# A change to a kernel

A Trainium2 kernel in raw Bass. Each change is traced through the code before it is run; then its result is given, and at the end why.

## The inputs

From the reference program:

~~~python
D_MODEL = 1024
BATCH = 1
SEQ = 256
DEPTH = 2
GRID_W = 64
CTX_LEN = 256
CHUNK = 128
Q_BLOCK = 128
RET_HEADS = 4
RET_DK = 32
RET_DV = 64
GLA_HEADS = 4
GLA_DK = 32
GLA_DV = 64
GLA_LOWRANK = 16
GLA_TAU = 16.0
DIFF_HEADS = 4
DIFF_DH = 64
ROPE_BASE = 10000.0
D_MIX = RET_HEADS * RET_DV + GLA_HEADS * GLA_DV + 2 * DIFF_HEADS * DIFF_DH
IN_WIDTHS = (RET_HEADS * RET_DK, RET_HEADS * RET_DK, RET_HEADS * RET_DV, RET_HEADS * RET_DV,
             GLA_HEADS * GLA_DK, GLA_HEADS * GLA_DK, GLA_HEADS * GLA_DV, GLA_HEADS * GLA_DV, GLA_LOWRANK,
             2 * DIFF_HEADS * DIFF_DH, 2 * DIFF_HEADS * DIFF_DH, 2 * DIFF_HEADS * DIFF_DH)
N_IN = 3088
N_EXPERTS = 64
TOP_K = 6
N_GROUPS = 8
TOPK_GROUPS = 4
D_EXPERT = 256
D_SHARED = 256
ROUTED_SCALE = 2.5
MOE_BLOCK = 128
EPS = 1e-6
kernel_name = 'hybrid_ret_gla_diffattn_moe_dit_block'
_drawn_inputs = setup_inputs
def setup_inputs(seed: int = 0) -> dict:
    key = jax.random.key(seed)
    ks = jax.random.split(key, 32)
    f32 = jnp.float32
    L, D = DEPTH, D_MODEL
    nrm = lambda k, shape, s: jax.random.normal(k, shape, f32) * s
    gamma = 1.0 - 2.0 ** (-5.0 - jnp.arange(RET_HEADS, dtype=f32))
    ret_logit0 = jnp.log(gamma) - jnp.log1p(-gamma)
    return {
        'x': nrm(ks[0], (BATCH, SEQ, D), 1.0),
        'c': nrm(ks[1], (BATCH, D), 1.0),
        'ctx': nrm(ks[2], (BATCH, CTX_LEN, D), 1.0),
        'c_ctx': nrm(ks[3], (D,), 1.0),
        'w_mod': nrm(ks[4], (L, D, 6 * D), 0.5 * D ** -0.5),
        'b_mod': nrm(ks[5], (L, 6 * D), 0.01),
        'g_pre_mix': 1.0 + nrm(ks[6], (L, D), 0.05),
        'g_post_mix': 1.0 + nrm(ks[7], (L, D), 0.05),
        'g_pre_ffn': 1.0 + nrm(ks[8], (L, D), 0.05),
        'g_post_ffn': 1.0 + nrm(ks[9], (L, D), 0.05),
        'w_in': nrm(ks[10], (L, D, N_IN), D ** -0.5),
        'w_out': nrm(ks[11], (L, D_MIX, D), D_MIX ** -0.5),
        'ret_decay_logit': ret_logit0[None, None, :] + nrm(ks[12], (L, 2, RET_HEADS), 0.1),
        'gla_w_gate': nrm(ks[13], (L, 2, GLA_LOWRANK, GLA_HEADS * GLA_DK), GLA_LOWRANK ** -0.5),
        'gla_b_gate': nrm(ks[14], (L, 2, GLA_HEADS * GLA_DK), 0.1),
        'gla_norm_g': 1.0 + nrm(ks[15], (L, GLA_DV), 0.05),
        'diff_lambda': nrm(ks[16], (L, 4, DIFF_DH), 0.1),
        'diff_norm_g': 1.0 + nrm(ks[17], (L, 2 * DIFF_DH), 0.05),
        'w_router': nrm(ks[18], (L, D, N_EXPERTS), D ** -0.5),
        'router_bias': nrm(ks[19], (L, N_EXPERTS), 0.01),
        'w_exp_gate': nrm(ks[20], (L, N_EXPERTS, D, D_EXPERT), D ** -0.5),
        'w_exp_up': nrm(ks[21], (L, N_EXPERTS, D, D_EXPERT), D ** -0.5),
        'w_exp_down': nrm(ks[22], (L, N_EXPERTS, D_EXPERT, D), D_EXPERT ** -0.5),
        'w_sh_gate': nrm(ks[23], (L, D, D_SHARED), D ** -0.5),
        'w_sh_up': nrm(ks[24], (L, D, D_SHARED), D ** -0.5),
        'w_sh_down': nrm(ks[25], (L, D_SHARED, D), D_SHARED ** -0.5),
    }
def setup_inputs(seed=0):
    import zlib
    import numpy as np
    out = dict(_drawn_inputs(seed))
    spreads = {}
    factors = {}
    for name, (base, spread) in spreads.items():
        noise = np.random.default_rng([zlib.crc32(name.encode()), seed]).standard_normal(out[name].shape)
        drawn = base * np.exp(spread * noise) if base else spread * noise
        out[name] = __import__('jax').numpy.asarray(drawn.astype(out[name].dtype))
    for name, factor in factors.items():
        out[name] = (out[name] * factor).astype(out[name].dtype)
    return out
~~~

## The kernel

This version passes the check below. Parts that the changes do not touch are left out, as marked.

~~~python
import math
from contextlib import ExitStack
import numpy as np
import concourse.bass as bass
from concourse import mybir
D = 1024
P = 128
KO = D // P
DEPTH = 2
SEQ = 256
CTX = 256
TOK = SEQ + CTX
TILES = TOK // P
# ... lines 14 to 20 left out
LOWRANK = 16
SLOTS = 64
SLOTW = 3 * KO * DE
NSLOT = 4
# ... lines 25 to 31 left out
IN_LOADS = ((0, 768), (768, 768), (1536, 528), (2064, 512), (2576, 512))
# ... lines 33 to 45 left out
        quarter, half = dh // 4, dh // 2
        dd = i % dh
        which, w = dd // half, dd % half
# ... lines 49 to 88 left out
COFF, _at = {}, 0
for _k, _v in CONSTS.items():
    COFF[_k] = (_at, _v.shape[1])
    _at += _v.shape[1]
CWIDTH = _at
def hybrid_block(nc, x, c, ctx, c_ctx, w_mod, b_mod, g_pre_mix, g_post_mix, g_pre_ffn, g_post_ffn,
# ... lines 95 to 101 left out
    def sem(name):
        if name not in sems:
            sems[name] = stack.enter_context(nc.semaphore(name))
        return sems[name]
    def sb(name, width, dt=f32, parts=P):
        return stack.enter_context(nc.sbuf_tensor(name, [parts, width], dt))
    def nt_of(l):
        return TILES if l < DEPTH - 1 else 2
    with stack:
# ... lines 111 to 113 left out
        qkreg = sb("qkreg", SLOTW)
        vreg = sb("vreg", SLOTW)
        areg = sb("areg", SLOTW)
        tmp = sb("tmp", 4096)
# ... lines 118 to 123 left out
        glag = sb("glag", DEPTH * 64)
        diffg = sb("diffg", DEPTH * 128)
# ... lines 126 to 132 left out
        st = sb("st", 384)
        glrT = areg[0:LOWRANK + 1, 6144 - TOK:6144]
# ... lines 135 to 143 left out
        eps = sb("eps", 1)
# ... lines 145 to 148 left out
        ident = const("ident")
        h2d = [nc.dram_tensor(f"h2_rows{l}", (nt_of(l) * P, D), f32).ap() for l in range(DEPTH)]
        yd = [nc.dram_tensor(f"expert_rows{l}", ((NE + extra_blocks(nt_of(l) * P)) * SLOTS, D), f32).ap()
              for l in range(DEPTH)]
        xgb = [hreg[:, i * D:(i + 1) * D] for i in range(2)]
        xTb = [hreg[:, (2 + i) * D:(3 + i) * D] for i in range(2)]
# ... lines 155 to 161 stand in the diff
        mixT = areg[:, 0:TILES * D].rearrange("p (k t) -> p k t", k=KO)
        slot = [wreg[:, 0:SLOTW], wreg[:, SLOTW:2 * SLOTW], qkreg[:, :], vreg[:, :]]
        qk = qkreg[:, :].rearrange("p (n t) -> p n t", t=TOK)
        RQ, RK, GQ, GK, DQ, DK = 0, 1, 2, 3, 4, 8
        vv = vreg[:, :].rearrange("p (n t w) -> p n t w", n=3, w=512)
        bc = qkreg[:, :].rearrange("p (v s d) -> p v s d", v=3, d=D)
        vec = vecs[:, :].rearrange("p (l n k) -> p l n k", l=DEPTH, k=KO)
        mods = modc[:, :].rearrange("p (l j k s) -> p l j k s", l=DEPTH, j=6, s=2)
        modb = [tmp[:, 3072 + i * P:3072 + (i + 1) * P] for i in range(2)]
        SH1, SC1, GT1, SH2, SC2, GT2 = range(6)
# ... lines 172 to 189 left out
        def bank_of(pe, key, pool="g"):
            b = pools[pool][turn[pool] % len(pools[pool])]
            turn[pool] += 1
            where[key] = (b, uses[b])
            if uses[b]:
                pe.wait_ge(free[b], uses[b])
            uses[b] += 1
            return bank[b]
        def done(ins, key):
            ins.then_inc(full[where[key][0]], 1)
        def product(eng, key):
            b, n = where[key]
            eng.wait_ge(full[b], n + 1)
            return bank[b]
        def release(ins, key):
            ins.then_inc(free[where[key][0]], 1)
        def taken(eng, key):
            b, n = where[key]
            eng.wait_ge(free[b], n + 1)
        def ge(eng, s, v):
            if not (isinstance(v, int) and v <= 0):
                eng.wait_ge(s, v)
        class Chain:
            def __init__(self, eng, name):
                self.eng, self.s, self.n = eng, sem(name), 0
            def __call__(self, ins):
                self.n += 1
                ins.then_inc(self.s, 1)
                self.eng.wait_ge(self.s, self.n)
# ... lines 219 to 221 left out
            def wait(self):
                if self.n:
                    self.eng.wait_ge(self.s, self.n)
        BOOT_LOADS = 26
        def boot(eng):
            eng.wait_ge(sem("boot_loaded"), 16 * BOOT_LOADS)
        def static_loads(l):
            return [("mod", n, i) for n in ([0] if l == 0 else []) for i in range(12)] + \
# ... lines 230 to 247 stand in the diff
            return (0, 1) if l < DEPTH - 1 else (0,)
        def x_ready(eng, l, t):
            if l == 0:
                boot(eng)
            else:
                eng.wait_ge(sem(f"x_done{l - 1}"), t + 1)
        @block.tensor
        def _(pe):
            mm, tr = nc.tensor.matmul, nc.tensor.transpose
            pe.wait_ge(sem("cond_done"), 1)
            for l in range(DEPTH):
                nt = nt_of(l)
                ntok = nt * P
                mcol = mods[:, l]
# ... lines 262 to 278 left out
                if l == 0:
                    for i in range(12):
                        mod_rows(0, 0, i)
                        if i == 0:
                            boot(pe)
# ... lines 284 to 300 stand in the diff
                        last = mm(b[0:n, 0:cols], w[:, k, col:col + n], hT[:, k, 0:cols], start=(k == 0), stop=(k == KO - 1))
                    done(last, key)
                def project(w, col, t, key, cols=512):
                    b = bank_of(pe, key)
                    for k in range(KO):
# ... lines 306 to 322 stand in the diff
                            rope(RK)
                    elif i == 2:
                        project_T(w, 0, LOWRANK, ("glr", l))
# ... lines 326 to 338 left out
                pe.wait_ge(sem(f"ones_row{l}"), 16)
# ... lines 340 to 446 left out
                def diff_scores(t, h):
                    k0 = 0 if t < 2 else SEQ
                    for m in range(2):
                        b = bank_of(pe, ("ds", l, t, h, m))
# ... lines 451 to 456 stand in the diff
                    if h == 0:
                        bank_of(pe, ("do", l, t), "l")
                    ob = bank[where[("do", l, t)][0]]
# ... lines 460 to 472 left out
                for u, (t, h) in enumerate(units):
# ... lines 474 to 480 left out
                    done(last, ("wt", l, u))
                    if l + 1 < DEPTH and u < 12:
# ... lines 483 to 499 stand in the diff
                        for i in range(4):
                            last = mm(b[:, i * P:(i + 1) * P], mcol[:, j, half * 4 + i, s:s + 1].to_broadcast([P, P]),
                                      ident, start=True, stop=True)
                        done(last, key + (half,))
# ... lines 504 to 512 stand in the diff
                    for half in range(2):
                        b = bank_of(pe, ("t3", l, t, half))
                        hv = tmp[:, (t % 2) * D:(t % 2 + 1) * D].rearrange("p (n k) -> p n k", k=KO)
                        for i in range(4):
# ... lines 517 to 528 stand in the diff
                    taken(pe, ("t3", l, t, 0))
                    taken(pe, ("t3", l, t, 1))
# ... lines 531 to 649 left out
        def _(sp):
# ... lines 651 to 655 left out
            sp.dma_start(cr[:, 0, :], c[0].rearrange("(p k) -> p k", k=KO)).then_inc(sem("cond_loaded"), 16)
            sp.dma_start(cr[:, 1, :], c_ctx.rearrange("(p k) -> p k", k=KO)).then_inc(sem("cond_loaded"), 16)
            def boot_loads():
# ... lines 659 to 673 left out
                    load(retl[:, l * 8:(l + 1) * 8], ret_decay_logit[l].rearrange("a b -> (a b)").partition_broadcast(P))
                load(hreg[:, 0:len(LEVELS) * P], level_masks)
# ... lines 676 to 689 stand in the diff
                    elif kind == "in":
                        col, width = IN_LOADS[i]
                        sp.dma_start(to[:, 0:KO * width].rearrange("p (k n) -> p k n", k=KO),
                                     w_in[l].rearrange("(p k) n -> p k n", k=KO)[:, :, col:col + width]).then_inc(s, 16)
# ... lines 694 to 696 left out
                    else:
                        for dst, src in ((to[:, 0:2048], w_sh_gate[l].rearrange("(p k) n -> p (k n)", k=KO)),
# ... lines 699 to 705 stand in the diff
                        sp.dma_start(slot[j][:, at:at + 2048], w[l, bass.ds(e, 1)].rearrange("o (p k) n -> p (o k n)", k=KO))\
                            .then_inc(sem(f"we{l}_{j}_loaded"), 16)
                    sp.dma_start(slot[j][:, 4096:6144].rearrange("p (m n) -> p m n", m=2), w_exp_down[l, bass.ds(e, 1)].rearrange("o (m p) n -> p (o m) n", m=2))\
                        .then_inc(sem(f"we{l}_{j}_loaded"), 16)
                product(sp, ("m", l, 1, nt - 1))
                expert(0, 0)
                sp.wait_ge(sem(f"h2_{l}"), nt)
# ... lines 713 to 717 left out
                with sp.Fori(1, HAND) as g:
                    for j in range(NSLOT):
                        sp.wait_ge(sem(f"down{l}"), (g - 1) * NSLOT + j + 1)
                        expert(g * NSLOT + j, j)
                sp.wait_ge(sem(f"routed{l}"), 1)
# ... lines 723 to 732 left out
            sp.wait_ge(sem("stored"), 32)
        @block.scalar
        def _(act):
            A = nc.scalar.activation
            chain = Chain(act, "act_chain")
# ... lines 738 to 744 left out
            A(lamt[:, 4:8], lamt[:, 0:4], ACT.Exp).then_inc(sem("boot_exps"), 1)
            act.wait_ge(sem("boot_ready"), 1)
            for l in range(DEPTH):
# ... lines 748 to 750 left out
                def copy(out_, in_, key, scale=1.0, func=ACT.Copy):
                    release(A(out_, in_, func, scale=scale), key)
                def root_mean_square(src, junk, s, name):
# ... lines 754 to 769 stand in the diff
                        b = product(act, key)
# ... lines 771 to 789 stand in the diff
                for n in range(4):
# ... lines 791 to 803 stand in the diff
                for v in list(range(NL)) + ["x"]:
                    n = NL if v == "x" else v
# ... lines 806 to 814 left out
                for h in range(4):
# ... lines 816 to 822 left out
                    A(E4[:, 3, :], dist, ACT.Exp, scale=nlb, bias=c256b).then_inc(sem(f"ret_E{l}"), 1)
# ... lines 824 to 826 left out
                def exps(u):
# ... lines 828 to 831 left out
                    for m in range(2):
                        key = ("ds", l, t, h, m)
                        act.wait_ge(sem(f"diff_max{l}"), u + 1)
                        last = A(tmp[:, (u % 2) * 1024 + m * 512:(u % 2) * 1024 + m * 512 + nk], product(act, key)[:, 0:nk],
                                 ACT.Exp, scale=DIFF_SCALE, bias=st[:, 64 + 8 * u + m:65 + 8 * u + m],
                                 accum_out=st[:, 66 + 8 * u + m:67 + 8 * u + m])
# ... lines 838 to 843 stand in the diff
                        exps(u + 1)
                    nk = TOK if t < 2 else CTX
                    key = ("wt", l, u)
                    b = product(act, key)
                    if u >= 2:
                        if units[u - 2][1] == 3:
                            product(act, ("do", l, units[u - 2][0]))
# ... lines 851 to 878 stand in the diff
                        copy(dst.rearrange("p (n k) -> p k n", k=KO)[:, half * 4:half * 4 + 4, :],
                             product(act, k)[:, :].rearrange("p (k n) -> p k n", k=4), k)
# ... lines 881 to 885 left out
                for v, j in enumerate((GT1, SC2, SH2)):
# ... lines 887 to 892 stand in the diff
                    taken(act, ("m", l, 0, t))
# ... lines 894 to 916 left out
                def gate(b, j):
                    act.wait_ge(sem(f"gate_up{l}"), b + 1)
                    ge(act, sem(f"hidden{l}"), b - 1)
                    A(silub[j % 2], bank[2 + j % 2][:, 0:P], ACT.Silu).then_inc(sem(f"gated{l}"), 1)
                def store(b, j):
                    ge(act, sem(f"y_out{l}"), b + 1)
                    for half in range(2):
                        act.dma_start(yd[l][bass.ds(b * SLOTS, SLOTS), half * 512:(half + 1) * 512],
                                      yb[j][half * SLOTS:(half + 1) * SLOTS, :]).then_inc(sem(f"y_stored{l}_{j}"), 16)
# ... lines 926 to 937 left out
                store(ng * NSLOT - 1, NSLOT - 1)
# ... lines 939 to 947 stand in the diff
            TT, TS, STT = V.tensor_tensor, V.tensor_scalar, V.scalar_tensor_tensor
            link = Chain(dve, "dve_chain")
            def total(out_, in_):
                return V.tensor_reduce(out_, in_, AX.X, ALU.add)
            V.memset(cond[:, :], 0.0).then_inc(sem("cond_padded"), 1)
            V.memset(eps[:, :], EPS)
            V.memset(areg[:, 0:512], 0.0).then_inc(sem("zeroed"), 1)
# ... lines 955 to 961 left out
            total(lamt[:, 0:4], prod4).then_inc(sem("boot_sums"), 1)
# ... lines 963 to 965 left out
            lnz = small[:, 0:16].rearrange("p (l a h) -> p l a h", l=DEPTH, a=2)
# ... lines 967 to 975 left out
            V.tensor_copy(lamt[:, 12:13], lamt[:, 8:9]).then_inc(sem("boot_ready"), 1)
            for l in range(DEPTH):
                nt = nt_of(l)
# ... lines 979 to 985 stand in the diff
                        product(dve, ("t1", l, t - 2, 1))
                    TS(tmp[:, (t % 2) * D:(t % 2 + 1) * D], Xt[:, t, :], st[:, 32 + t:33 + t], None, ALU.mult)\
                        .then_inc(sem(f"xn1_{l}"), 1)
# ... lines 989 to 1002 left out
                def mod_gains(n):
                    for i in range(12):
                        taken(dve, ("modt", n, i))
                    for j, g in ((SC1, 0), (GT1, 1), (SC2, 2), (GT2, 3)):
# ... lines 1007 to 1023 stand in the diff
                    part = tmp[:, 2048 + 256 * (i % 2):2304 + 256 * (i % 2)]
                    c_, s_ = (const("cos_r"), const("sin_r")) if n < 4 else (const("cos_d"), const("sin_d"))
                    release(TT(part, b[:, 0:SEQ], s_, ALU.mult), key)
                    link(TT(qk[:, n, 0:SEQ], qk[:, n, 0:SEQ], c_, ALU.mult))
                    taken(dve, key)
# ... lines 1029 to 1037 stand in the diff
                for h in range(4):
                    key = ("gs", l, "d", h)
# ... lines 1040 to 1088 left out
                for h in range(4):
# ... lines 1090 to 1098 left out
                    V.tensor_copy(lamt[:, 13:14], lamt[:, 8:9]).then_inc(sem(f"ret_D{l}"), 1)
# ... lines 1100 to 1109 left out
                def maxima(u):
# ... lines 1111 to 1113 left out
                    for m in range(2):
                        b = product(dve, ("ds", l, t, h, m))
# ... lines 1116 to 1121 stand in the diff
                        maxima(u + 1)
                    if l + 1 < DEPTH and 1 <= u <= 12:
# ... lines 1124 to 1131 left out
                    link(TS(st[:, o + 7:o + 8], st[:, o + 7:o + 8], lamt[:, 8 + l:9 + l], None, ALU.mult))
                    p0 = tmp[:, (u % 2) * 1024:(u % 2) * 1024 + nk]
# ... lines 1134 to 1162 stand in the diff
                        taken(dve, ("bc", l, j, s, 1))
                for t in range(nt):
# ... lines 1165 to 1168 left out
                    TT(Xt[:, t, :], Xt[:, t, :], mix[:, t, :], ALU.add).then_inc(sem(f"x_mid{l}"), 1)
# ... lines 1170 to 1176 left out
                    TT(h2, h2, bc[:, 2, s, :], ALU.add).then_inc(sem(f"h2_{l}"), 1)
# ... lines 1178 to 1310 left out
                def hidden_T(b, j):
                    ge(dve, sem(f"hidT{l}"), b + 1)
                    ge(dve, sem(f"down{l}"), b - 1)
                    V.tensor_copy(hidTb[j % 2], bank[4 + j % 2][:, 0:P]).then_inc(sem(f"hidT_copied{l}"), 1)
                def y_out(b, g, j):
                    ge(dve, sem(f"down{l}"), b + 1)
                    ge(dve, sem(f"y_stored{l}_{j}"), g * 32)
                    V.tensor_copy(yb[j], bank[6 + j % 2][:, :]).then_inc(sem(f"y_out{l}"), 1)
# ... lines 1319 to 1330 left out
                group(0)
                with dve.Fori(1, ng) as g:
# ... lines 1333 to 1338 stand in the diff
                    for k in range(TOPK):
                        i = t * TOPK + k
                        dve.wait_ge(sem(f"back{l}_{i % NBACK}"), 16 * (i // NBACK + 1))
# ... lines 1342 to 1357 stand in the diff
            pool.wait_ge(sem("zeroed"), 1)
            pool.wait_ge(sem("modded0"), 1)
            for l in range(DEPTH):
                n = extra_blocks(nt_of(l) * P) * SLOTS // P
                pool.dma_start(yd[l][NE * SLOTS:, :].rearrange("(p n) (h a) -> p (n h) a", p=P, h=2),
                               areg[:, 0:512].unsqueeze(1).to_broadcast([P, 2 * n, 512])).then_inc(sem("cleared"), 16)
# ... lines 1364 to 1417 left out
~~~

## The check

Each version is built for the chip and then run in the instruction-level simulator with its race detector on. The run must end, and the outputs must be finite and agree with the reference within bounds. A version can fail by a data race, a semaphore race, a deadlock, NaN or inf, wrong values, a read of memory that it has not written, or a refusal by the build. The simulator fills memory that was never written with NaN and refuses most reads of bytes that still belong to an earlier tile.

## Change 1, to the kernel above

~~~diff
--- before.py
+++ after.py
@@ -155,7 +155,7 @@
         yb = [tmp[:, i * 512:(i + 1) * 512] for i in range(NSLOT)]
         silub, hidb, hidTb = ([tmp[:, at + i * P:at + (i + 1) * P] for i in range(2)] for at in (2048, 2304, 2560))
         NBACK = 8
-        backb = [(vreg[:, i * D:(i + 1) * D] if i < 6 else qkreg[:, (i - 4) * D:(i - 3) * D]) for i in range(NBACK)]
+        backb = [(vreg if i < 4 else qkreg)[:, (2 + i % 4) * D:(3 + i % 4) * D] for i in range(NBACK)]
         Xt = X[:, :].rearrange("p (t d) -> p t d", t=TILES)
         hT = hreg[:, :].rearrange("p (k t) -> p k t", k=KO)
         mix = hreg[:, :].rearrange("p (t d) -> p t d", t=TILES)
@@ -230,18 +230,28 @@
                 [("in", l, i) for i in range(len(IN_LOADS))] + \
                 [("mod", n, i) for n in range(l + 1, min(l + 2, DEPTH)) for i in range(12)] + \
                 [("out", l, 0), ("out", l, 1), ("sh", l, 0)]
+        def placed(l):
+            held, out_ = {}, []
+            for m, item in enumerate(static_loads(l)):
+                s = item[2] % NSLOT if item[:2] == ("mod", 0) else m % 2
+                out_.append((item, s, held.get(s)))
+                held[s] = item
+            return out_
         def loaded(eng, l, item):
-            loads = static_loads(l)
-            n = loads.index(item)
-            dmas = sum(3 if loads[m][0] == "sh" else 1 for m in range(n % 2, n + 1, 2))
-            eng.wait_ge(sem(f"w{l}_{n % 2}_loaded"), 16 * dmas)
-            return slot[n % 2]
+            dmas = 0
+            place = {i: s for i, s, _ in placed(l)}
+            for i, s, _ in placed(l):
+                dmas += (3 if i[0] == "sh" else 1) * (s == place[item])
+                if i == item:
+                    break
+            eng.wait_ge(sem(f"w{l}_{s}_loaded"), 16 * dmas)
+            return slot[s]
         def last_use(item):
             kind, l, i = item
             if kind == "mod":
                 return "modp", l, i
             if kind == "in":
-                return (("v", l, 0, 3), ("v", l, 1, 3), ("qk", l, DQ + 3), ("qk", l, DK + 3), ("v", l, 2, 3))[i]
+                return (("qk", l, RK), ("v", l, 1, 3), ("qk", l, DQ + 3), ("qk", l, DK + 3), ("v", l, 2, 3))[i]
             return "m", l, i, nt_of(l) - 1
         block = stack.enter_context(nc.Block())
         def streams(l):
@@ -284,17 +294,6 @@
                         else:
                             mod_turned(0, i - 1)
                     mod_turned(0, 11)
-                for t in range(TILES):
-                    pe.wait_ge(sem(f"xn1_{l}"), t + 1)
-                    for half in range(2):
-                        b = bank_of(pe, ("t1", l, t, half))
-                        xn = tmp[:, (t % 2) * D:(t % 2 + 1) * D].rearrange("p (n k) -> p n k", k=KO)
-                        for i in range(4):
-                            last = tr(b[:, i * P:(i + 1) * P], xn[:, :, half * 4 + i], ident)
-                        done(last, ("t1", l, t, half))
-                for t in range(TILES):
-                    taken(pe, ("t1", l, t, 0))
-                    taken(pe, ("t1", l, t, 1))
                 def project_T(w, col, n, key, cols=TOK):
                     b = bank_of(pe, key)
                     for k in range(KO):
@@ -306,17 +305,33 @@
                         last = mm(b[:, 0:cols], hT[:, k, t * P:(t + 1) * P], w[:, k, col:col + cols],
                                   start=(k == 0), stop=(k == KO - 1))
                     done(last, key)
+                w_first = loaded(pe, l, ("in", l, 0))[:, 0:KO * IN_LOADS[0][1]].rearrange("p (k n) -> p k n", k=KO)
+                def first_values(t):
+                    taken(pe, ("t1", l, t, 0))
+                    taken(pe, ("t1", l, t, 1))
+                    project(w_first, 2 * P, t, ("v", l, 0, t), 512 if t < nt else 256)
+                for t in range(TILES):
+                    pe.wait_ge(sem(f"xn1_{l}"), t + 1)
+                    for half in range(2):
+                        b = bank_of(pe, ("t1", l, t, half))
+                        xn = tmp[:, (t % 2) * D:(t % 2 + 1) * D].rearrange("p (n k) -> p n k", k=KO)
+                        for i in range(4):
+                            last = tr(b[:, i * P:(i + 1) * P], xn[:, :, half * 4 + i], ident)
+                        done(last, ("t1", l, t, half))
+                    if t:
+                        first_values(t - 1)
+                first_values(TILES - 1)
                 def rope(n):
                     taken(pe, ("qk", l, n))
                     b = bank_of(pe, ("rope", l, n))
                     done(mm(b[:, 0:SEQ], const("perm_r" if n < 4 else "perm_d"), qk[:, n, 0:SEQ],
                             start=True, stop=True), ("rope", l, n))
                 for i, (_, width) in enumerate(IN_LOADS):
-                    w = loaded(pe, l, ("in", l, i))[:, 0:KO * width].rearrange("p (k n) -> p k n", k=KO)
+                    w = (loaded(pe, l, ("in", l, i)) if i else slot[0])[:, 0:KO * width].rearrange("p (k n) -> p k n", k=KO)
                     if i < 2:
                         project_T(w, 0, P, ("qk", l, 2 * i), ntok)
                         project_T(w, P, P, ("qk", l, 2 * i + 1))
-                        for t in range(TILES):
+                        for t in range(TILES if i else 0):
                             project(w, 2 * P, t, ("v", l, i, t), 512 if t < nt else 256)
                         if i == 0:
                             rope(RQ)
@@ -451,6 +466,14 @@
                         r = slice(64 * m, 64 * m + 64)
                         done(mm(b[:, 0:TOK - k0], qk[r, DQ + h, t * P:(t + 1) * P], qk[r, DK + h, k0:TOK],
                                 start=True, stop=True), ("ds", l, t, h, m))
+                def mix_T(t):
+                    pe.wait_ge(sem(f"mixed{l}"), t + 1)
+                    for half in range(2):
+                        b = bank_of(pe, ("t2", l, t, half))
+                        mv = mix[:, t, :].rearrange("p (n k) -> p n k", k=KO)
+                        for i in range(4):
+                            last = tr(b[:, i * P:(i + 1) * P], mv[:, :, half * 4 + i], ident)
+                        done(last, ("t2", l, t, half))
                 def diff_out(u):
                     t, h = units[u]
                     kts = (0, 1, 2, 3) if t < 2 else (2, 3)
@@ -483,17 +506,11 @@
                         mod_rows(l, l + 1, u)
                     if l + 1 < DEPTH and 0 < u <= 12:
                         mod_turned(l + 1, u - 1)
+                    if h == 3 and t:
+                        mix_T(t - 1)
                     if u:
                         diff_out(u - 1)
                 diff_out(len(units) - 1)
-                for t in range(nt):
-                    pe.wait_ge(sem(f"mixed{l}"), t + 1)
-                    for half in range(2):
-                        b = bank_of(pe, ("t2", l, t, half))
-                        mv = mix[:, t, :].rearrange("p (n k) -> p n k", k=KO)
-                        for i in range(4):
-                            last = tr(b[:, i * P:(i + 1) * P], mv[:, :, half * 4 + i], ident)
-                        done(last, ("t2", l, t, half))
                 def broadcast(j, s, key):
                     for half in range(2):
                         b = bank_of(pe, key + (half,))
@@ -504,9 +521,6 @@
                 for j in (GT1, SC2, SH2):
                     for s in streams(l):
                         broadcast(j, s, ("bc", l, j, s))
-                for t in range(nt):
-                    taken(pe, ("t2", l, t, 0))
-                    taken(pe, ("t2", l, t, 1))
                 w2 = [loaded(pe, l, ("out", l, half))[:, 0:4096].rearrange("p (k n) -> p k n", k=KO) for half in range(2)]
                 def h2_T(t):
                     pe.wait_ge(sem(f"h2_{l}"), t + 1)
@@ -517,12 +531,16 @@
                             last = tr(b[:, i * P:(i + 1) * P], hv[:, :, half * 4 + i], ident)
                         done(last, ("t3", l, t, half))
                 for t in range(nt):
+                    taken(pe, ("t2", l, t, 0))
+                    taken(pe, ("t2", l, t, 1))
                     for half in range(2):
                         b = bank_of(pe, ("m", l, half, t))
                         for k in range(KO):
                             last = mm(b[:, :], mixT[:, k, t * P:(t + 1) * P], w2[half][:, k, :], start=(k == 0), stop=(k == KO - 1))
                         done(last, ("m", l, half, t))
-                    if t:
+                    if t == 0:
+                        mix_T(nt - 1)
+                    else:
                         h2_T(t - 1)
                 h2_T(nt - 1)
                 for t in range(nt):
@@ -676,14 +694,14 @@
                 assert n[0] == BOOT_LOADS
             for l in range(DEPTH):
                 nt = nt_of(l)
-                loads = static_loads(l)
-                for m, item in enumerate(loads):
-                    if m >= 2:
-                        product(sp, last_use(loads[m - 2]))
+                for m, (item, s_, before) in enumerate(placed(l)):
+                    if before:
+                        product(sp, last_use(before))
                     elif l:
                         sp.wait_ge(sem(f"down{l - 1}"), ng_before * NSLOT)
+                        sp.wait_ge(sem(f"added{l - 1}"), 1 + 7 * m)
                     kind, lw, i = item
-                    to, s = slot[m % 2], sem(f"w{l}_{m % 2}_loaded")
+                    to, s = slot[s_], sem(f"w{l}_{s_}_loaded")
                     if kind == "mod":
                         sp.dma_start(to[:, 0:4096].rearrange("p (k n) -> p k n", k=KO),
                                      w_mod[lw].rearrange("(p k) n -> p k n", k=KO)[:, :, i * 512:(i + 1) * 512]).then_inc(s, 16)
@@ -699,7 +717,7 @@
                                          (to[:, 2048:4096], w_sh_up[l].rearrange("(p k) n -> p (k n)", k=KO)),
                                          (to[:, 4096:6144], w_sh_down[l].rearrange("(p m) n -> p (m n)", m=2))):
                             sp.dma_start(dst, src).then_inc(s, 16)
-                    if l == 0 and m == 1:
+                    if l == 0 and m == 3:
                         boot_loads()
                 def expert(e, j):
                     for at, w in ((0, w_exp_gate), (2048, w_exp_up)):
@@ -754,16 +772,10 @@
                     chain(A(junk, src, ACT.Square, accum_out=st[:, s:s + 1]))
                     A(st[:, s + 1:s + 2], st[:, s:s + 1], ACT.Sqrt, scale=1.0 / D, bias=eps[:, 0:1])\
                         .then_inc(sem(name), 1)
-                for t in range(TILES):
+                def stats(l, t):
                     x_ready(act, l, t)
                     root_mean_square(Xt[:, t, :], tmp[:, 2048:3072], 2 * t, f"rms1_{l}")
-                ones_at = COFF["ones"][0]
-                act.dma_start(glrT[LOWRANK:LOWRANK + 1, :].rearrange("o (n a) -> o n a", a=P),
-                              consts[0:1, ones_at:ones_at + P].unsqueeze(1).to_broadcast([1, TILES, P]))\
-                    .then_inc(sem(f"ones_row{l}"), 16)
-                act.wait_ge(sem(f"modded{l}"), 1)
-                mcol = mods[:, l]
-                for t in range(TILES):
+                def enter(l, t):
                     s = 0 if t < 2 else 1
                     for half in range(2):
                         key = ("t1", l, t, half)
@@ -771,19 +783,37 @@
                         for i in range(4):
                             k = half * 4 + i
                             last = A(hT[:, k, t * P:(t + 1) * P], b[:, i * P:(i + 1) * P], ACT.Identity,
-                                     scale=mcol[:, SC1, k, s:s + 1], bias=mcol[:, SH1, k, s:s + 1])
+                                     scale=mods[:, l, SC1, k, s:s + 1], bias=mods[:, l, SH1, k, s:s + 1])
                         release(last, key)
-                def read_v(i, t):
+                def read_v(l, i, t):
                     key = ("v", l, i, t)
                     b = product(act, key)
-                    if t < nt:
+                    if t < nt_of(l):
                         A(vv[:, i, t, 256:512], b[:, 256:512], ACT.Silu)
                     copy(vv[:, i, t, 0:256], b[:, 0:256], key)
+                def enter_tile(l, t):
+                    enter(l, t)
+                    if t:
+                        read_v(l, 0, t - 1)
+                    if t == TILES - 1:
+                        read_v(l, 0, t)
+                def row_of_ones(l):
+                    ones_at = COFF["ones"][0]
+                    act.dma_start(glrT[LOWRANK:LOWRANK + 1, :].rearrange("o (n a) -> o n a", a=P),
+                                  consts[0:1, ones_at:ones_at + P].unsqueeze(1).to_broadcast([1, TILES, P]))\
+                        .then_inc(sem(f"ones_row{l}"), 16)
+                if l == 0:
+                    for t in range(TILES):
+                        stats(0, t)
+                    row_of_ones(0)
+                    act.wait_ge(sem("modded0"), 1)
+                    for t in range(TILES):
+                        enter_tile(0, t)
                 for i in range(2):
                     copy(qk[:, 2 * i, 0:ntok], product(act, ("qk", l, 2 * i))[:, 0:ntok], ("qk", l, 2 * i), GLA_SCALE if i else 1.0)
                     copy(qk[:, 2 * i + 1, :], product(act, ("qk", l, 2 * i + 1))[:, :], ("qk", l, 2 * i + 1), 1.0 if i else RET_SCALE)
-                    for t in range(TILES):
-                        read_v(i, t)
+                    for t in range(TILES if i else 0):
+                        read_v(l, i, t)
                 copy(glrT[0:LOWRANK, :], product(act, ("glr", l))[0:LOWRANK, :], ("glr", l))
                 for n in range(4):
                     copy(qk[:, DQ + n, 0:ntok], product(act, ("qk", l, DQ + n))[:, 0:ntok], ("qk", l, DQ + n))
@@ -791,13 +821,12 @@
                     copy(qk[:, DK + n, :], product(act, ("qk", l, DK + n))[:, :], ("qk", l, DK + n))
                 for t in range(TILES):
                     copy(vv[:, 2, t, :], product(act, ("v", l, 2, t))[:, :], ("v", l, 2, t))
+                lnz = tmp[:, 1024:2048]
                 for t in range(TILES):
-                    if t >= 2:
-                        taken(act, ("z", l, t - 2))
-                    a = tmp[:, 1024 + (t % 2) * 512:1280 + (t % 2) * 512]
-                    chain(A(a, product(act, ("z", l, t))[:, 0:256], ACT.Abs))
-                    chain(A(a, a, ACT.Exp, scale=-1.0))
-                    A(a, a, ACT.Ln, bias=1.0).then_inc(sem(f"lnz{l}"), 1)
+                    last = A(lnz[:, t * 256:(t + 1) * 256], product(act, ("z", l, t))[:, 0:256], ACT.Abs)
+                chain(last)
+                chain(A(lnz, lnz, ACT.Exp, scale=-1.0))
+                A(lnz, lnz, ACT.Ln, bias=1.0).then_inc(sem(f"lnz{l}"), 1)
                 NL = len(LEVELS) + 1
                 for t in range(TILES):
                     taken(act, ("z", l, t))
@@ -838,6 +867,24 @@
                         release(last, key)
                 def diff_read(t):
                     copy(mix[:, t, 512:1024], product(act, ("do", l, t))[:, :], ("do", l, t))
+                def squares(t):
+                    taken(act, ("og", l, t))
+                    taken(act, ("or", l, t))
+                    taken(act, ("do", l, t))
+                    if t >= 2:
+                        act.wait_ge(sem(f"head_ss{l}"), t - 1)
+                    A(areg[:, 4096 + (t % 2) * D:4096 + (t % 2 + 1) * D], mix[:, t, :], ACT.Square).then_inc(sem(f"head_sq{l}"), 1)
+                def roots(t):
+                    act.wait_ge(sem(f"head_ss{l}"), t + 1)
+                    o = 256 + 32 * t
+                    A(st[:, o + 12:o + 20], st[:, o:o + 8], ACT.Sqrt, scale=1.0 / 64, bias=eps[:, 0:1])
+                    A(st[:, o + 20:o + 24], st[:, o + 8:o + 12], ACT.Sqrt, scale=1.0 / 128, bias=eps[:, 0:1])\
+                        .then_inc(sem(f"head_rms{l}"), 1)
+                def read_mix_T(t):
+                    for half in range(2):
+                        key = ("t2", l, t, half)
+                        copy(mixT[:, half * 4:half * 4 + 4, t * P:(t + 1) * P],
+                             product(act, key)[:, :].rearrange("p (k n) -> p k n", k=4), key)
                 exps(0)
                 for u, (t, h) in enumerate(units):
                     if u + 1 < len(units):
@@ -851,28 +898,17 @@
                         else:
                             act.wait_ge(sem(f"diff_o{l}"), 3 * units[u - 2][0] + units[u - 2][1] + 1)
                     copy(tmp[:, 2048 + (u % 2) * 512:2048 + (u % 2) * 512 + nk], b[:, 0:nk], key)
-                    if u and h == 0:
+                    if t and h == 0:
                         diff_read(t - 1)
+                    if t and h == 1:
+                        squares(t - 1)
+                    if t and h == 2:
+                        roots(t - 1)
+                    if t and h == 3:
+                        read_mix_T(t - 1)
                 diff_read(nt - 1)
-                for t in range(nt):
-                    taken(act, ("og", l, t))
-                    taken(act, ("or", l, t))
-                    taken(act, ("do", l, t))
-                for t in range(nt):
-                    if t >= 2:
-                        act.wait_ge(sem(f"head_ss{l}"), t - 1)
-                    A(tmp[:, (t % 2) * D:(t % 2 + 1) * D], mix[:, t, :], ACT.Square).then_inc(sem(f"head_sq{l}"), 1)
-                for t in range(nt):
-                    act.wait_ge(sem(f"head_ss{l}"), t + 1)
-                    o = 256 + 32 * t
-                    A(st[:, o + 12:o + 20], st[:, o:o + 8], ACT.Sqrt, scale=1.0 / 64, bias=eps[:, 0:1])
-                    A(st[:, o + 20:o + 24], st[:, o + 8:o + 12], ACT.Sqrt, scale=1.0 / 128, bias=eps[:, 0:1])\
-                        .then_inc(sem(f"head_rms{l}"), 1)
-                for t in range(nt):
-                    for half in range(2):
-                        key = ("t2", l, t, half)
-                        copy(mixT[:, half * 4:half * 4 + 4, t * P:(t + 1) * P],
-                             product(act, key)[:, :].rearrange("p (k n) -> p k n", k=4), key)
+                squares(nt - 1)
+                roots(nt - 1)
                 def read_row(dst, key):
                     for half in range(2):
                         k = key + (half,)
@@ -887,6 +923,8 @@
                     for s in streams(l):
                         read_row(bc[:, v, s, :], ("bc", l, j, s))
                 for t in range(nt):
+                    if t == 1:
+                        read_mix_T(nt - 1)
                     for half in range(2):
                         key = ("m", l, half, t)
                         copy(mix[:, t, half * 512:(half + 1) * 512], product(act, key)[:, :], key)
@@ -939,9 +977,15 @@
                 act.wait_ge(sem(f"down{l}"), ng * NSLOT)
                 for s in streams(l):
                     read_row(qkreg[:, s * D:(s + 1) * D], ("bc", l, GT2, s))
+                if l + 1 < DEPTH:
+                    row_of_ones(l + 1)
+                    act.wait_ge(sem(f"modded{l + 1}"), 1)
                 for t in range(nt):
                     act.wait_ge(sem(f"added{l}"), (t + 1) * TOPK)
                     root_mean_square(areg[:, t * D:(t + 1) * D], tmp[:, 2048:3072], 24 + 2 * t, f"rms4_{l}")
+                    if l + 1 < DEPTH:
+                        stats(l + 1, t)
+                        enter_tile(l + 1, t)
         @block.vector
         def _(dve):
             V = nc.vector
@@ -979,7 +1023,7 @@
                 ntok = nt * P
                 nx = extra_blocks(ntok)
                 npr = (NE + nx + NSLOT) // 2
-                def normalised(t):
+                def normalised(l, t):
                     dve.wait_ge(sem(f"rms1_{l}"), t + 1)
                     link(V.reciprocal(st[:, 32 + t:33 + t], st[:, 2 * t + 1:2 * t + 2]))
                     if t >= 2:
@@ -1007,17 +1051,17 @@
                         gain = vec[:, n, g, :].unsqueeze(2).to_broadcast([P, KO, 2])
                         last = STT(mods[:, n, j], mods[:, n, j], 1.0 if j in (SC1, SC2) else 0.0, gain, ALU.add, ALU.mult)
                     last.then_inc(sem(f"modded{n}"), 1)
-                normalised(0)
-                normalised(1)
                 if l == 0:
+                    normalised(0, 0)
+                    normalised(0, 1)
                     for i in range(12):
                         mod_copy(0, i)
                         if i:
                             mod_column(0, i - 1)
                     mod_column(0, 11)
                     mod_gains(0)
-                normalised(2)
-                normalised(3)
+                    normalised(0, 2)
+                    normalised(0, 3)
                 for i, n in enumerate((RQ, RK, 4, 5, 6, 7, 8, 9, 10, 11)):
                     key = ("rope", l, n)
                     b = product(dve, key)
@@ -1029,9 +1073,9 @@
                     TT(qk[:, n, 0:SEQ], qk[:, n, 0:SEQ], part, ALU.add).then_inc(sem(f"roped{l}"), 1)
                 for t in range(TILES):
                     key = ("z", l, t)
-                    dve.wait_ge(sem(f"lnz{l}"), t + 1)
+                    dve.wait_ge(sem(f"lnz{l}"), 1)
                     b = product(dve, key)
-                    a = 1024 + (t % 2) * 512
+                    a = 1024 + t * 256
                     release(STT(la[:, t, :], b[:, 0:256], 0.0, tmp[:, a:a + 256], ALU.min, ALU.subtract), key)
                 if l == 0:
                     dve.wait_ge(sem("cleared"), 16 * DEPTH)
@@ -1116,6 +1160,27 @@
                         last = V.tensor_reduce(st[:, o + 4 + m:o + 5 + m], b[:, 0:nk], AX.X, ALU.max)
                     link(last)
                     TS(st[:, o:o + 2], st[:, o + 4:o + 6], -DIFF_SCALE, None, ALU.mult).then_inc(sem(f"diff_max{l}"), 1)
+                def head_sums(t):
+                    dve.wait_ge(sem(f"head_sq{l}"), t + 1)
+                    sq = areg[:, 4096 + (t % 2) * D:4096 + (t % 2 + 1) * D]
+                    o = 256 + 32 * t
+                    total(st[:, o:o + 8], sq[:, 0:512].rearrange("p (n a) -> p n a", a=64))
+                    total(st[:, o + 8:o + 12], sq[:, 512:1024].rearrange("p (n a) -> p n a", a=128))\
+                        .then_inc(sem(f"head_ss{l}"), 1)
+                def head_norms(t):
+                    o = 256 + 32 * t
+                    dve.wait_ge(sem(f"head_rms{l}"), t + 1)
+                    link(V.reciprocal(st[:, o + 12:o + 24], st[:, o + 12:o + 24]))
+                    m8 = mix[:, t, 0:512].rearrange("p (n a) -> p n a", a=64)
+                    m4 = mix[:, t, 512:1024].rearrange("p (n a) -> p n a", a=128)
+                    TT(m8, m8, st[:, o + 12:o + 20].unsqueeze(2).to_broadcast([P, 8, 64]), ALU.mult)
+                    link(TT(m4, m4, st[:, o + 20:o + 24].unsqueeze(2).to_broadcast([P, 4, 128]), ALU.mult))
+                    TT(mix[:, t, 0:256], mix[:, t, 0:256], vv[:, 0, t, 256:512], ALU.mult)
+                    link(TT(mix[:, t, 256:512], mix[:, t, 256:512], vv[:, 1, t, 256:512], ALU.mult))
+                    g4 = mix[:, t, 256:512].rearrange("p (n a) -> p n a", a=64)
+                    TT(g4, g4, glag[:, l * 64:(l + 1) * 64].unsqueeze(1).to_broadcast([P, 4, 64]), ALU.mult)
+                    TT(m4, m4, diffg[:, l * 128:(l + 1) * 128].unsqueeze(1).to_broadcast([P, 4, 128]), ALU.mult)\
+                        .then_inc(sem(f"mixed{l}"), 1)
                 maxima(0)
                 for u, (t, h) in enumerate(units):
                     if u + 1 < len(units):
@@ -1134,29 +1199,14 @@
                     p1 = tmp[:, (u % 2) * 1024 + 512:(u % 2) * 1024 + 512 + nk]
                     link(TS(p1, p1, st[:, o + 7:o + 8], None, ALU.mult))
                     STT(p0, p0, st[:, o + 6:o + 7], p1, ALU.mult, ALU.add).then_inc(sem(f"diff_w{l}"), 1)
+                    if t and h == 1:
+                        head_sums(t - 1)
+                    if t and h == 2:
+                        head_norms(t - 1)
+                head_sums(nt - 1)
+                head_norms(nt - 1)
                 if l + 1 < DEPTH:
                     mod_gains(l + 1)
-                for t in range(nt):
-                    dve.wait_ge(sem(f"head_sq{l}"), t + 1)
-                    sq = tmp[:, (t % 2) * D:(t % 2 + 1) * D]
-                    o = 256 + 32 * t
-                    total(st[:, o:o + 8], sq[:, 0:512].rearrange("p (n a) -> p n a", a=64))
-                    total(st[:, o + 8:o + 12], sq[:, 512:1024].rearrange("p (n a) -> p n a", a=128))\
-                        .then_inc(sem(f"head_ss{l}"), 1)
-                for t in range(nt):
-                    o = 256 + 32 * t
-                    dve.wait_ge(sem(f"head_rms{l}"), t + 1)
-                    link(V.reciprocal(st[:, o + 12:o + 24], st[:, o + 12:o + 24]))
-                    m8 = mix[:, t, 0:512].rearrange("p (n a) -> p n a", a=64)
-                    m4 = mix[:, t, 512:1024].rearrange("p (n a) -> p n a", a=128)
-                    TT(m8, m8, st[:, o + 12:o + 20].unsqueeze(2).to_broadcast([P, 8, 64]), ALU.mult)
-                    link(TT(m4, m4, st[:, o + 20:o + 24].unsqueeze(2).to_broadcast([P, 4, 128]), ALU.mult))
-                    TT(mix[:, t, 0:256], mix[:, t, 0:256], vv[:, 0, t, 256:512], ALU.mult)
-                    link(TT(mix[:, t, 256:512], mix[:, t, 256:512], vv[:, 1, t, 256:512], ALU.mult))
-                    g4 = mix[:, t, 256:512].rearrange("p (n a) -> p n a", a=64)
-                    TT(g4, g4, glag[:, l * 64:(l + 1) * 64].unsqueeze(1).to_broadcast([P, 4, 64]), ALU.mult)
-                    TT(m4, m4, diffg[:, l * 128:(l + 1) * 128].unsqueeze(1).to_broadcast([P, 4, 128]), ALU.mult)\
-                        .then_inc(sem(f"mixed{l}"), 1)
                 for s in streams(l):
                     for j in (GT1, SC2, SH2):
                         taken(dve, ("bc", l, j, s, 0))
@@ -1333,6 +1383,16 @@
                     group(g)
                 hidden_T(ng * NSLOT - 1, NSLOT - 1)
                 y_out(ng * NSLOT - 1, ng - 1, NSLOT - 1)
+                for s in streams(l):
+                    taken(dve, ("bc", l, GT2, s, 0))
+                    taken(dve, ("bc", l, GT2, s, 1))
+                def residual(t):
+                    s = 0 if t < 2 else 1
+                    dve.wait_ge(sem(f"rms4_{l}"), t + 1)
+                    link(V.reciprocal(st[:, 40 + t:41 + t], st[:, 25 + 2 * t:26 + 2 * t]))
+                    f = areg[:, t * D:(t + 1) * D]
+                    link(STT(f, f, st[:, 40 + t:41 + t], qkreg[:, s * D:(s + 1) * D], ALU.mult, ALU.mult))
+                    TT(Xt[:, t, :], Xt[:, t, :], f, ALU.add).then_inc(sem(f"x_done{l}"), 1)
                 for t in range(nt):
                     taken(dve, ("sd", l, t, 0))
                     taken(dve, ("sd", l, t, 1))
@@ -1342,16 +1402,13 @@
                         f = areg[:, t * D:(t + 1) * D]
                         STT(f, backb[i % NBACK], w6[:, i:i + 1], f, ALU.mult, ALU.add).then_inc(sem(f"added{l}"), 1)
                         dve.wait_ge(sem(f"added{l}"), i + 1)
-                for s in streams(l):
-                    taken(dve, ("bc", l, GT2, s, 0))
-                    taken(dve, ("bc", l, GT2, s, 1))
-                for t in range(nt):
-                    s = 0 if t < 2 else 1
-                    dve.wait_ge(sem(f"rms4_{l}"), t + 1)
-                    link(V.reciprocal(st[:, 40 + t:41 + t], st[:, 25 + 2 * t:26 + 2 * t]))
-                    f = areg[:, t * D:(t + 1) * D]
-                    link(STT(f, f, st[:, 40 + t:41 + t], qkreg[:, s * D:(s + 1) * D], ALU.mult, ALU.mult))
-                    TT(Xt[:, t, :], Xt[:, t, :], f, ALU.add).then_inc(sem(f"x_done{l}"), 1)
+                        if t and k == 1:
+                            residual(t - 1)
+                        if t and k == 3 and l + 1 < DEPTH:
+                            normalised(l + 1, t - 1)
+                residual(nt - 1)
+                if l + 1 < DEPTH:
+                    normalised(l + 1, nt - 1)
         @block.gpsimd
         def _(pool):
             G = nc.gpsimd
~~~

### Trace

1. Hunks in order.
   - `backb`: ring slots 0-3 become vreg columns 2D-6D, slots 4-7 qkreg columns 2D-6D.
   - `placed`/`loaded`/`last_use`: four slots for layer 0's first 12 loads; last use of "in" 0 becomes `("qk", l, RK)`.
   - PE: t1 transposes interleave with `first_values`; `mix_T` moves into the units and the m loop.
   - SP: loads follow `placed`; adds waits on `added`; boot loads after m == 3.
   - ACT: `stats`, `enter`, `read_v` run for layer 1 inside layer 0's tail; `lnz` is one 1024-wide pass; squares go to areg 4096:6144; roots and mixT copies move into the units.
   - DVE: `normalised`, `residual`, `head_sums`, `head_norms` interleaved likewise.

2. Ring. SLOTW = 3*8*256 = 6144 = 6D, so `(2 + i % 4) * D:(3 + i % 4) * D` ends at 6D: in bounds, eight disjoint pieces. Columns 0:2D of vreg are vv n = 0 (4*512), which `read_v(1, 0, t)` now writes during the additions. Columns 0:2D of qkreg hold the GT2 rows. Neither meets the ring.

3. Loads, layer 0. m = 0..11 use slots 0,1,2,3,0,... "in" 0 is m = 12, slot 0, before = mod 8. "in" 1 is m = 13, slot 1, before = mod 9. "in" 2 is m = 14, slot 0, before = "in" 0. Mods for layer 1 fail `item[:2] == ("mod", 0)`, so they use m % 2. `loaded` counts only loads of the item's slot and breaks at the item with `s` equal to its place. The hard-wired `slot[0]` for i = 0 agrees in layer 0 (m = 12) and layer 1 (m = 0).

4. Does the boot order hang? SP issues mods 0-3 with no wait, then boot loads, then m = 4 waits for modp 0. PE computes mod row 0 before `boot(pe)`. No cycle. Slots 2 and 3 are qkreg and vreg: ACT's first writes there follow products of PE matmuls issued after all the mod matmuls, and the Trainium skill's TensorE page has MATMULs complete in program order. Boot-time users of those regions in unprinted lines cannot be tested.

5. Last use of "in" 0. PE runs `first_values` for four tiles, then project_T for RQ and RK. RK is the last reader of slot 0, so SP's load of "in" 2 is held by the right product. "in" 1 still ends with v 1 3.

6. Layer 1 loads. `before` is None for m = 0, 1; the waits are down0 complete and added0 >= 1 or 8, out of 24. The first eight additions need neither load, so no cycle. The shared expert's weights were used before `taken(dve, ("sd", ...))`, which precedes the additions.

7. Layer boundary by hand. DVE adds tile 0 (added 6); ACT makes rms4 for tile 0. DVE at t=1,k=1 runs residual(0), x_done0 = 1. ACT stats(1,0) then gives rms1_1 = 1, and DVE at k=3 runs normalised(1,0). PE sees xn1_1 = 1, transposes; ACT enters tile 0, then waits added 12, which DVE reaches without it. Tile 2: normalised waits t1 of tile 0. Last: residual(3), normalised(1,3) follow the loop. PE allocates t1(0), t1(1), v0, t1(2), v1, t1(3), v2, v3; ACT consumes in that order. The chain advances.

8. Does the tail overwrite live data? xn goes to tmp 0:2048, which is yb: additions read rows gathered back from `yd`, and the gather's own waits are unprinted. Junk tmp 2048:3072 follows ACT's wait for all down products. hT overwrites xgb/xTb after that same wait. qk writes at qkreg 0 follow t1(3), hence xn1_1 = 4, hence residual(3), the last GT2 reader.

9. `row_of_ones(1)` writes areg row 16, 5632:6144; f occupies 0:4096. Layer 0's squares at that place were followed by head_ss, on which ACT waited in `roots`. Closed.

10. lnz. tmp 1024:2048 receives four 256-wide tiles; `chain(last)` waits for the fourth Abs, and the skill's PSUM page calls the ScalarE queue strict FIFO, so the earlier three are covered. DVE waits lnz >= 1 and reads `1024 + t * 256`: same bytes. But four z banks are now held until the Ln. Does pool "g" have four? The pool table is left out; a smaller one would hang PE. This stays open.

11. Heads in units. For t = 1: at h = 0 ACT runs diff_read(0); PE's diff_out of (0,3) comes after wt of (1,0), whose inputs exist. At h = 1 ACT does exps(u+1), wt copy, squares(0); DVE gives maxima(u+1) and diff_w(u) before head_sums(0). At h = 2 roots(0) waits head_ss 1, already coming; head_norms(0) waits head_rms. At h = 3 PE's mix_T(0) waits mixed 1, and ACT reads after its wt copy. No order cycle. st reaches 256+96+24 = 376 of 384.

12. Banks there. At h = 3 mix_T adds two after wt, modp and modt; then come the next unit's two ds. If all share one round-robin pool, modp's bank returns at the sixth later allocation with six banks, which is wt(u+1), after mod_copy may run. With fewer it could stall. The pool split is unprinted.

13. End of attention. Removed PE waits on t2 return per tile in the m loop. nt = 4: t=0 needs t2(0); mix_T(3) follows m(0); ACT reads t2(3) before copying m(1), matching the banks. nt = 2 works likewise with mix_T(1). ACT's copy of m(0) over mix tile 0 follows the transposes, since m(0) is a later PE product. mixT tile 3 is waited on by `taken` at t=3.

14. mixT 0:4096 and the squares now write areg during the units. Do older readers remain? ACT writes after PE products in the unit loop, later than a PE reader issued ahead of the loop; squares(t) also takes og and or of its tile. Other areg tenants are unprinted.

15. Nothing printed fails. The riskiest new access is hT and vv written for layer 1 during additions; ACT's down wait and the moved `backb` close it. Residual risk is in bank counts and unprinted areg tenants. The forecast is a pass.

Verdict before the run: it passes the check (chance of passing: 75 in 100).

### Result

The version passed the check.

## Why change 1 passed

A near version failed with a data race:

~~~text
RaceCondition: Single-core race (core 0)
WRITE(vreg) without proper synchronization with prior op READ(vreg) which is DVE instruction #787, but this WRITE is only synchronized with DVE instructions through #786.
[cut]
~~~

From that version to this one:

~~~diff
--- before.py
+++ after.py
@@ -156,5 +156,5 @@
         silub, hidb, hidTb = ([tmp[:, at + i * P:at + (i + 1) * P] for i in range(2)] for at in (2048, 2304, 2560))
         NBACK = 8
-        backb = [(vreg[:, i * D:(i + 1) * D] if i < 6 else qkreg[:, (i - 4) * D:(i - 3) * D]) for i in range(NBACK)]
+        backb = [(vreg if i < 4 else qkreg)[:, (2 + i % 4) * D:(3 + i % 4) * D] for i in range(NBACK)]
         Xt = X[:, :].rearrange("p (t d) -> p t d", t=TILES)
         hT = hreg[:, :].rearrange("p (k t) -> p k t", k=KO)
~~~

The most fragile place is the layer boundary, where `read_v(1, 0, t)` runs while DVE is still adding layer 0's gathered rows. It writes `vv[:, 0, t, ...]`, which is vreg columns 0:2048.

In the near version `backb[0]` and `backb[1]` were those same columns. ACT's copy for tile 0 follows `enter(1, 1)`, hence xn1_1 = 2, hence `normalised(1, 1)`, which DVE runs at t = 2, k = 3. The next addition is i = 16, and 16 % 8 = 0, so it reads `backb[0]` with nothing ordering it before the ACT write. The message fits: synchronized through #786 (likely the `TS` that raises xn1_1), in conflict with the READ of vreg in #787 (likely that `STT`). It names neither the writer nor the lines.

The line `(vreg if i < 4 else qkreg)[:, (2 + i % 4) * D:(3 + i % 4) * D]` moves the ring to 2048:6144 of both registers. What later falls on those columns, `vv` n = 1 and 2 and `qk` from index 4, comes after t1 of tile 3, so after xn1_1 = 4 and every addition. GT2's rows stay in qkreg 0:2048.

The deciding rule comes from the code and the message: with no drain or barrier between, an engine is ordered behind another engine's compute only as far as the increments on compute instructions that it waited for, directly or through another engine, and the compute ahead of them in the same queue (the message says "through #786").

The trace in hindsight. The forecast was right. Step 2 decided it: it placed `vv` n = 0 in vreg 0:2D, saw that it is written "during the additions", and found the new ring outside it; step 15 named this as the riskiest access. Step 7 supplies the order that makes the overlap in time real, though it did not work out which addition would collide under the old ring.

Steps 10, 12 and 14 left doubts on unprinted lines: the bank pools and areg's other tenants. Step 12 also assumed where the next unit's scores are issued. The pass settles in the simulator that four held z banks and the inserted `mix_T` do not hang, and that no areg race was found; nothing about the chip was run.

To carry over. When the next layer's first writes are pulled into the tail of the current one, list the columns they write and compare them with every buffer the tail still reads, using the last instruction the writer has waited for. A ring that is harmless after a phase boundary can collide once that boundary is overlapped.
